# A change to a kernel

A Trainium2 kernel in Tile for eight cores. Each change is traced through the code before it is run; then its result is given, and at the end why.

## The inputs

From the reference program:

~~~python
D_MODEL = 1024
BATCH = 1
SEQ = 256
DEPTH = 2
PLE_DIM = 256
HEAD_DIM = 64
N_HEADS_A = 8
N_HEADS_B = 8
N_KV_B = 2
GQA_REP = N_HEADS_B // N_KV_B
N_HEADS_TOTAL = N_HEADS_A + N_HEADS_B
D_MIX = N_HEADS_TOTAL * HEAD_DIM
DILATED_PATTERNS = ((128, 1), (512, 4), (2048, 16))
Q_BLOCK_A = 128
CMP_BLOCK = 32
CMP_STRIDE = 16
CMP_HIDDEN = 256
SEL_BLOCK = 64
SEL_TOP = 16
N_LOCAL_BLOCKS = 2
WINDOW = 512
Q_BLOCK_B = 64
N_GROUPS = 4
EXPERTS_PER_GROUP = 4
N_EXPERTS = N_GROUPS * EXPERTS_PER_GROUP
D_EXPERT = 512
TOP_K_IN_GROUP = 2
RMS_EPS = 1e-6
NEG = -1e30
FORCE_BONUS = 1e4
A_W = N_HEADS_A * HEAD_DIM
B_Q = N_HEADS_B * HEAD_DIM
B_KV = N_KV_B * HEAD_DIM
B_GATE = N_HEADS_B * 3
SPLITS = (A_W, A_W, A_W, B_Q, B_KV, B_KV, B_KV, B_KV, B_KV, B_KV, B_GATE)
N_IN = sum(SPLITS)
kernel_name = "hybrid_dilated_nsa_hmoe_block"
_drawn_inputs = setup_float32
def setup_float32(seed: int = 0) -> dict:
    key = jax.random.key(0)
    ks = jax.random.split(key, 22)
    f32 = jnp.float32
    nrm = lambda k, shape, fan_in: jax.random.normal(k, shape, f32) * fan_in ** -0.5
    gain = lambda k, shape: 1.0 + 0.02 * jax.random.normal(k, shape, f32)
    return {
        "x": jax.random.normal(ks[0], (BATCH, SEQ, D_MODEL), f32),
        "p": jax.random.normal(ks[1], (DEPTH, BATCH, SEQ, PLE_DIM), f32),
        "attn_norm": gain(ks[2], (DEPTH, D_MODEL)),
        "w_in": nrm(ks[3], (DEPTH, D_MODEL, N_IN), D_MODEL),
        "w_out": nrm(ks[4], (DEPTH, D_MIX, D_MODEL), D_MIX),
        "w_cmp_k1": nrm(ks[5], (DEPTH, CMP_BLOCK * HEAD_DIM, CMP_HIDDEN), CMP_BLOCK * HEAD_DIM),
        "w_cmp_k2": nrm(ks[6], (DEPTH, CMP_HIDDEN, HEAD_DIM), CMP_HIDDEN),
        "w_cmp_v1": nrm(ks[7], (DEPTH, CMP_BLOCK * HEAD_DIM, CMP_HIDDEN), CMP_BLOCK * HEAD_DIM),
        "w_cmp_v2": nrm(ks[8], (DEPTH, CMP_HIDDEN, HEAD_DIM), CMP_HIDDEN),
        "cmp_pos": 0.02 * jax.random.normal(ks[9], (DEPTH, 2, CMP_BLOCK, HEAD_DIM), f32),
        "ffn_norm": gain(ks[10], (DEPTH, D_MODEL)),
        "w_route_group": nrm(ks[11], (DEPTH, D_MODEL, N_GROUPS), D_MODEL),
        "b_route_group": 0.01 * jax.random.normal(ks[12], (DEPTH, N_GROUPS), f32),
        "w_route_expert": nrm(ks[13], (DEPTH, D_MODEL, N_EXPERTS), D_MODEL),
        "b_route_expert": 0.01 * jax.random.normal(ks[14], (DEPTH, N_EXPERTS), f32),
        "w_expert_gate": nrm(ks[15], (DEPTH, N_EXPERTS, D_MODEL, D_EXPERT), D_MODEL),
        "w_expert_up": nrm(ks[16], (DEPTH, N_EXPERTS, D_MODEL, D_EXPERT), D_MODEL),
        "w_expert_down": nrm(ks[17], (DEPTH, N_EXPERTS, D_EXPERT, D_MODEL), D_EXPERT),
        "ple_norm": gain(ks[18], (DEPTH, D_MODEL)),
        "w_ple_gate": nrm(ks[19], (DEPTH, D_MODEL, D_MODEL), D_MODEL),
        "w_ple_proj": nrm(ks[20], (DEPTH, PLE_DIM, D_MODEL), PLE_DIM),
        "final_norm": gain(ks[21], (D_MODEL,)),
    }
def setup_float32(seed=0):
    import zlib
    import numpy as np
    out = dict(_drawn_inputs(seed))
    spreads = {}
    factors = {'cmp_pos': 4.191,
     'b_route_group': 4.126,
     'b_route_expert': 5.626,
     'ple_norm': 23.866,
     'final_norm': 7.496}
    for name, (base, spread) in spreads.items():
        noise = np.random.default_rng([zlib.crc32(name.encode()), seed]).standard_normal(out[name].shape)
        drawn = base * np.exp(spread * noise) if base else spread * noise
        out[name] = jnp.asarray(drawn.astype(out[name].dtype))
    for name, factor in factors.items():
        out[name] = (out[name] * factor).astype(out[name].dtype)
    return out
def setup_inputs():
    return {k: jnp.asarray(v).astype(jnp.bfloat16) for k, v in setup_float32(0).items()}
~~~

## The kernel

This version passes the check below. Parts that the changes do not touch are left out, as marked.

~~~python
import numpy as np
from concourse import mybir
import concourse.bass as bass
BF = mybir.dt.bfloat16
F32 = mybir.dt.float32
ACT = mybir.ActivationFunctionType
ALU = mybir.AluOpType
AX = mybir.AxisListType
GR = [list(range(8))]
EN = mybir.EngineType
NEG = -1e30
EPS = 1e-6
def input_shard_spec():
    ax = ("core_a", "core_b", "hbm")
    return {
        "w_out": (None, None, ax),
        "w_expert_gate": (None, ax, None, None),
        "w_expert_up": (None, ax, None, None),
        "w_expert_down": (None, ax, None, None),
        "w_ple_gate": (None, None, ax),
        "w_ple_proj": (None, None, ax),
        "ffn_norm": (None, ax),
        "ple_norm": (None, ax),
        "final_norm": (ax,),
        "w_cmp_k1": (None, ("core_b", "hbm"), None),
        "w_cmp_v1": (None, ("core_b", "hbm"), None),
        "cmp_pos": (None, None, ("core_b", "hbm"), None),
        "w_route_group": (None, ax, None),
        "w_route_expert": (None, ax, None),
# ... lines 30 to 49 left out
def kernel(tc, ins, outs):
    nc = tc.nc
    V, S, T, G = nc.vector, nc.scalar, nc.tensor, nc.gpsimd
    tab = nc.inline_tensor(_tables(), name="bias_tables")
    idn = nc.inline_tensor(np.eye(128, dtype=np.float32), name="identity_table")
    tri_iota = np.concatenate([np.triu(np.ones((128, 128), np.float32), 1),
                               np.broadcast_to(np.arange(64, dtype=np.float32) - 1000.0, (128, 64))], 1)
    trt = nc.inline_tensor(np.ascontiguousarray(tri_iota), name="before_table")
    NW = 643
    with tc.sbuf_pool(name="w", bufs=1) as wp, tc.sbuf_pool(name="act", bufs=2) as ap, \
            tc.sbuf_pool(name="small", bufs=2) as sp, tc.psum_pool(name="ps", bufs=1) as pp:
        pid = nc.sync.partition_id()
        grp = pid // 4
        vpid = nc.vector.partition_id()
        vgrp = vpid // 4
        vsub = vpid % 4
        psub = nc.tensor.partition_id() % 4
        def psum(shape, dt=F32, tag="mm", bufs=4):
            return pp.tile(shape, dt, name=tag, tag=tag, bufs=bufs)
        DEP = mybir.DependencyInfo(mybir.DependencyClass.Sync, mybir.DependencyReason.DATA)
        issued = []
        def ld(out, in_, small=False):
            d = nc.sync.dma_start(out=out, in_=in_)
            if small:
                return
            for g in gate:
                tc.add_manual_dep(d.ins, g.ins.name, DEP, reason="load pacing")
            if depth[0] and len(issued) >= depth[0]:
                tc.add_manual_dep(d.ins, issued[-depth[0]].ins.name, DEP, reason="load pacing")
            issued.append(d)
# ... lines 80 to 82 left out
        def pump(g, us):
            gate[:] = [g]
            while todo and us > 0:
                c, f = todo.pop(0)
                us -= c
                f()
            gate[:] = []
        W = [wp.tile([128, 8, NW], BF, name=f"win{l}", tag=f"win{l}") for l in range(2)]
        wi = ins["w_in"]
        WSRC = [(2048, 64, grp), (2176, 64, grp), (0, 64, pid), (1536, 64, pid), (512, 64, pid), (2304, 64, grp),
                (2560, 64, grp), (1024, 64, pid), (2432, 64, grp), (2688, 64, grp), (2816, 3, pid)]
        def win_items(l):
            o, r = 0, []
            for base, n, who in WSRC:
                def f(o=o, n=n, base=base, who=who):
                    ld(W[l][:, :, o:o + n], wi[l, :, bass.ds(base + n * who, n)].rearrange("(k p) n -> p k n", p=128))
                r.append((0.73, f))
                o += n
            return r
        cw, wo, ew, pw = {}, {}, {}, {}
        for l in range(2):
            for i in range(2):
                cw[l, i] = (wp.tile([128, 4, 256], BF, name=f"c1_{l}_{i}"), wp.tile([128, 2, 64], BF, name=f"c2_{l}_{i}"))
            wo[l] = wp.tile([128, 8, 128], BF, name=f"wo{l}")
            for e in range(2):
                if (l, e) != (1, 1):
                    ew[l, e] = [wp.tile([128, 8, 512], BF, name=f"eg{l}{e}", tag=f"eg{l}{e}"),
                                wp.tile([128, 8, 512], BF, name=f"eu{l}{e}", tag=f"eu{l}{e}"),
                                wp.tile([128, 4, 1024], BF, name=f"ed{l}{e}")]
            pw[l] = (wp.tile([128, 8, 128], BF, name=f"pg{l}"), wp.tile([128, 2, 128], BF, name=f"pr{l}"),
                     wp.tile([128, 2, 256], BF, name=f"pt{l}"))
        def cmp_items(l):
            r = []
            for i, (n1, n2) in enumerate((("w_cmp_k1", "w_cmp_k2"), ("w_cmp_v1", "w_cmp_v2"))):
                r.append((0.8, lambda i=i, n1=n1: ld(cw[l, i][0][:], ins[n1][l].rearrange("(j p) n -> p j n", p=128))))
                r.append((0.2, lambda i=i, n2=n2: ld(cw[l, i][1][:], ins[n2][l].rearrange("(m p) n -> p m n", p=128))))
            return r
        def wout_items(l):
            return [(0.73, lambda hh=hh: ld(wo[l][hh * 64:(hh + 1) * 64, :, :],
                                            ins["w_out"][l, hh * 512:(hh + 1) * 512, :].rearrange("(k p) n -> p k n", p=64)))
                    for hh in range(2)]
        def exp_items(l):
            r = []
            for e in range(2):
                for j, nm in enumerate(("w_expert_gate", "w_expert_up", "w_expert_down")):
                    src = ins[nm][l, e].rearrange("(k p) n -> p k n", p=128)
                    half = 2 if j < 2 else 1
                    for q in range(4):
                        r.append((0.8, lambda e=e, j=j, src=src, q=q, half=half:
                                  ld(ew[l, e][j][:, q * half:(q + 1) * half, :], src[:, q * half:(q + 1) * half, :])))
            return r
        def ple_items(l):
            return [(1.46, lambda: ld(pw[l][0][:], ins["w_ple_gate"][l].rearrange("(k p) n -> p k n", p=128))),
                    (0.36, lambda: ld(pw[l][1][:], ins["w_ple_proj"][l].rearrange("(k p) n -> p k n", p=128))),
                    (0.36, lambda: ld(pw[l][2][:], ins["p"][l, 0].rearrange("(h p) n -> p h n", p=128)))]
        xt = ap.tile([128, 2, 1024], BF, name="xt", tag="oall", bufs=1)
        for h in range(2):
            ld(xt[:, h, :], ins["x"][0, h * 128:(h + 1) * 128, :])
        ident = wp.tile([128, 128], F32, name="ident")
        nc.scalar.dma_start(out=ident[:], in_=idn[:, :])
        vec = wp.tile([16, 128], BF, name="vec")
        nc.scalar.dma_start(out=vec[0:8, :], in_=ins["attn_norm"][0].rearrange("(k p) -> k p", p=128))
        nc.scalar.dma_start(out=vec[8:10, :], in_=ins["ffn_norm"][:, :])
        nc.scalar.dma_start(out=vec[10:12, :], in_=ins["ple_norm"][:, :])
        posr = wp.tile([16, 128], BF, name="posr")
        nc.scalar.dma_start(out=posr[:], in_=ins["cmp_pos"].rearrange("l i (j a) d -> (l i j) (a d)", a=2))
        awake = sp.tile([128, 2], F32, name="awake", bufs=1)
        V.memset(awake[:], 0.0)
        S.activation(awake[:], awake[:], ACT.Tanh)
        cits = cmp_items(0)
        cits[0][1]()
        cits[2][1]()
        vec1 = wp.tile([1, 128], BF, name="vec1")
        ld(vec1[:], ins["attn_norm"][1:2, bass.ds(128 * pid, 128)], small=True)
        bt = wp.tile([128, 828], F32, name="bt")
        xo = wp.tile([128, 2, 128], BF, name="xo")
        fgb = wp.tile([128, 3, 128], BF, name="fgb")
        wrb = wp.tile([128, 2, 20], BF, name="wrb")
        rbias = wp.tile([128, 2, 20], BF, name="rbias")
        tio = wp.tile([128, 192], F32, name="tio")
        tri, iota = tio[:, 0:128], tio[:, 128:192]
        depth[0] = 4
        its = win_items(0)
        table = [(1.26, lambda: ld(bt[:], tab[bass.ds(pid * 128, 128), :]))]
        its = its[:6] + table + its[6:7] + its[10:] + its[7:10] + [cits[1], cits[3]]
        for c, f in its:
            f()
        ld(xo[:], ins["x"][0, :, bass.ds(128 * pid, 128)].rearrange("(h p) n -> p h n", p=128))
        for c, f in wout_items(0):
            f()
        ld(wrb[:, :, 0:4], ins["w_route_group"].rearrange("l p c -> p l c"), small=True)
        ld(wrb[:, :, 4:20], ins["w_route_expert"].rearrange("l p c -> p l c"), small=True)
        ld(fgb[:, 2, :], ins["final_norm"][:].unsqueeze(0).to_broadcast([128, 128]), small=True)
        ld(fgb[:, 0:2, :], ins["ffn_norm"][:, :].unsqueeze(0).to_broadcast([128, 2, 128]), small=True)
        exi = exp_items(0)
        for c, f in exi[:4]:
            f()
        ld(rbias[:, :, 0:4], ins["b_route_group"][:, :].unsqueeze(0).to_broadcast([128, 2, 4]), small=True)
        ld(rbias[:, :, 4:20], ins["b_route_expert"][:, :].unsqueeze(0).to_broadcast([128, 2, 16]), small=True)
        ld(tio[:], trt[:, :], small=True)
        for c, f in exi[4:] + ple_items(0):
            f()
        depth[0] = 0
        w1 = win_items(1)
        c1 = cmp_items(1)
        todo += w1[:2] + [c1[0], c1[2]] + w1[2:7] + w1[10:] + w1[7:10] + [c1[1], c1[3]] + wout_items(1) + exp_items(1) + ple_items(1)
        identb = wp.tile([128, 128], BF, name="identb")
        V.tensor_copy(identb[:], ident[:])
        ones = wp.tile([128, 128], BF, name="ones")
        V.memset(ones[:], 1.0)
        nhalf = wp.tile([128, 2], F32, name="nhalf")
        V.memset(nhalf[:], -0.5)
        vps = psum([128, 16], BF, tag="bc", bufs=1)
        T.transpose(vps[:, 0:12], vec[0:12, :], identb[0:12, 0:12])
        vecs = wp.tile([128, 13], F32, name="vecs")
        V.tensor_scalar_mul(vecs[:, 0:8], vps[:, 0:8], 32.0)
        wrg = wp.tile([128, 2, 20], F32, name="wrg")
        bA, bB = bt[:, 0:384], bt[:, 384:768]
        bC = bt[:, 768:798].rearrange("p (h c) -> p h c", h=2)
        vC = bt[:, 798:828].rearrange("p (h c) -> p h c", h=2)
        ssum = sp.tile([128, 2], F32, name="ssum")
        junk = ap.tile([128, 1024], BF, name="junk", bufs=1)
        junk2 = ap.tile([128, 1024], F32, name="junk2", tag="xs", bufs=1)
        V.tensor_tensor_reduce(junk2[:], xt[:, 0, :], xt[:, 0, :], 1.0, 0.0, ALU.mult, ALU.add, ssum[:, 0:1])
        S.activation(junk[:], xt[:, 1, :], ACT.Square, accum_out=ssum[:, 1:2])
        V.tensor_scalar_add(ssum[:], ssum[:], 1024 * EPS)
        hT = ap.tile([128, 8, 256], BF, name="hT0", tag="every", bufs=1)
        for k in range(8):
            ps = psum([128, 256], BF)
            for h in range(2):
                T.transpose(ps[:, h * 128:(h + 1) * 128], xt[:, h, k * 128:(k + 1) * 128], identb[:])
            if k < 5:
                V.tensor_scalar_mul(hT[:, k, :], ps[:], vecs[:, k:k + 1])
            else:
                S.activation(hT[:, k, :], ps[:], ACT.Copy, scale=vecs[:, k:k + 1])
        V.tensor_scalar_mul(vecs[:, 8:11], vps[:, 8:11], 32.0)
        V.tensor_scalar_mul(vecs[:, 11:12], vps[:, 11:12], 16.0)
        T.transpose(vps[:, 12:13], vec1[:], identb[0:1, 0:1])
        V.tensor_scalar_mul(vecs[:, 12:13], vps[:, 12:13], 32.0)
        pps = psum([128, 64], BF)
        T.transpose(pps[:, 0:16], posr[:], identb[0:16, 0:16])
        pos = wp.tile([128, 4, 4], BF, name="pos")
        V.tensor_copy(pos[:], pps[:, 0:16].rearrange("p (c j) -> p c j", c=4))
        def own_x():
            ps = psum([128, 256], BF)
            for h in range(2):
                T.transpose(ps[:, h * 128:(h + 1) * 128], xo[:, h, :], identb[:])
            xT = ap.tile([128, 256], F32, name="xT")
            V.tensor_copy(xT[:], ps[:])
            return xT
        trib = wp.tile([128, 128], BF, name="trib")
        def warm(src, n, tag="o", bufs=1, after=None):
            wps = psum([128, 256], F32, tag=tag, bufs=bufs)
            for i in range(n):
                m = T.matmul(wps[:], src[:, 0:128], src[:, 0:256], start=True, stop=True)
                if after is not None and i == 0:
                    tc.add_manual_dep(m.ins, after.ins.name, DEP, reason="keep PE's clock up")
        def rstd_of(ss):
            r = sp.tile([128, 2], F32, name="rstd")
            marks["pow"] = G.tensor_tensor(r[:], ss, nhalf[:], ALU.pow)
            return r
        def rowbc(cols, first=None):
            ps = psum([128, 256], F32, tag="bc", bufs=1)
            for h in range(2):
                T.matmul(ps[:, h * 128:(h + 1) * 128], cols[:, h:h + 1].to_broadcast([128, 128]), ident[:],
                         start=True, stop=True)
            o = ap.tile([128, 256], F32, name="rb")
            if first:
                first(ps)
            S.copy(o[:], ps[:])
            return o
        def gather(dst, src, pattern):
            with tc.collective(replica_groups=GR, shared_outs=[dst[:]], sems=1) as cc:
                (recv,) = cc.sems
                if pattern == "ag":
                    inc = cc.remote_dma_broadcast_einops(dst[:], src[:], remote_sem=recv, repeat="R p f -> S p R f")
                else:
                    inc = cc.remote_dma_broadcast_einops(dst[:], src[:], remote_sem=recv, rearrange="R p S f -> S p R f")
                cc.wait_inc(recv, inc, acquire=[dst[:]])
        H3 = ((0, 128), (128, 384))
        class Softmax:
            def __init__(self, q, k, p0, nbias):
                self.nbias = nbias
                self.ps = ps = psum([128, 384], F32)
                T.matmul(ps[:, 0:128], q[p0:p0 + 64, 0:128], k[p0:p0 + 64, 0:128], start=True, stop=True)
                T.matmul(ps[:, 128:384], q[p0:p0 + 64, 128:256], k[p0:p0 + 64, 0:256], start=True, stop=True)
            def maxes(self):
                self.sb = sb = ap.tile([128, 384], F32, name="sc", bufs=3)
                self.mx = mx = sp.tile([128, 2], F32, name="mx")
                for h, (a, b) in enumerate(H3):
                    V.tensor_tensor_reduce(sb[:, a:b], self.ps[:, a:b], self.nbias[:, a:b], 1.0, 3e38, ALU.add, ALU.min,
                                           mx[:, h:h + 1])
            def exps(self):
                self.P = P = ap.tile([128, 384], BF, name="P", bufs=3)
                self.den = den = sp.tile([128, 2], F32, name="den")
                for h, (a, b) in enumerate(H3):
                    S.activation(P[:, a:b], self.sb[:, a:b], ACT.Exp, bias=self.mx[:, h:h + 1], scale=-1.0,
                                 accum_out=den[:, h:h + 1])
            def scale(self):
                for h, (a, b) in enumerate(H3):
                    V.tensor_scalar_mul(self.P[:, a:b], self.P[:, a:b], self.den[:, h:h + 1])
            def turn(self, copy):
                pt = psum([128, 384], BF, tag="tp", bufs=2)
                for b in range(3):
                    T.transpose(pt[:, b * 128:(b + 1) * 128], self.P[:, b * 128:(b + 1) * 128], identb[:])
                self.PT = PT = ap.tile([128, 384], BF, name="PT", bufs=3)
                copy(PT[:], pt[:])
                return PT
        def attention(l, hT, rs, w, proj):
            pkv = psum([128, 15, 8], F32)
            for k in range(8):
                T.matmul(pkv[:], w[:, k, 0:128],
                         hT[:, k, 0:256].rearrange("p (c s) -> p c s", s=8)[:, bass.ds(psub, 15, 2), :],
                         start=(k == 0), stop=(k == 7))
            rbs = sp.tile([128, 15, 8], F32, name="rbs", bufs=2)
            def own_blocks(rbp):
                V.tensor_copy(rbs[:], rbp[:, 0:256].rearrange("p (c s) -> p c s", s=8)[:, bass.ds(vsub, 15, 2), :])
            rb = rowbc(rs, own_blocks)
            psq = proj(128, 128)
            blk = ap.tile([128, 2, 4, 15], BF, name="blk")
            kv = sp.tile([128, 2, 15, 4], F32, name="kv", bufs=2)
# ... lines 304 to 311 left out
            qT = ap.tile([128, 256], BF, name="qT")
# ... lines 313 to 319 left out
            hp = sp.tile([128, 60], F32, name="hp", bufs=2)
            marks["hp"] = S.copy(hp[:], hid[:].rearrange("p a b c -> p (a b c)"))
            hall = sp.tile([128, 8, 60], F32, name="hall", bufs=1)
            gather(hall, hp, "ag")
            kT = ap.tile([128, 256], BF, name="kT")
            V.tensor_mul(kT[:], psk[:], rb[:])
            A = Softmax(qT, kT, 0, bA)
            B = Softmax(qT, kT, 64, bB)
# ... lines 328 to 332 left out
            kw = ap.tile([128, 256], BF, name="kw")
            V.tensor_mul(kw[64:128, :], psw[0:64, :], rb[0:64, :])
            vt = ap.tile([128, 2, 192], BF, name="vt")
            gt = sp.tile([128, 2, 3], F32, name="gt")
            hrs = sp.tile([128, 2], F32, name="hrs")
            G.tensor_scalar_mul(hrs[:], rs[:], 0.5)
            hs = sp.tile([128, 60], F32, name="hs", bufs=2)
            hu = sp.tile([128, 60], F32, name="hu", bufs=2)
            marks["c", l] = V.tensor_reduce(hs[:], hall[:, bass.ds(vgrp * 4, 4), :].rearrange("p r c -> p c r"), AX.X, ALU.add)
            if l == 1:
                pump(marks["hp"], 7.4)
            V.scalar_tensor_tensor(hu[:], hs[:], 0.044715, hs[:], ALU.mult, ALU.mult)
            V.scalar_tensor_tensor(hu[:], hu[:], 1.0, hs[:], ALU.add, ALU.mult)
            S.activation(hu[:], hu[:], ACT.Tanh, scale=0.7978845608028654)
            C = Softmax(qT, kw, 64, bB)
            V.reciprocal(A.den[:], A.den[:])
            A.scale()
            vps = []
            def vproj(h):
                ps = psum([128, 195], F32)
                vps.append(ps)
                for k in range(8):
                    T.matmul(ps[:], hT[:, k, h * 128:(h + 1) * 128], w[:, k, 448:643], start=(k == 0), stop=(k == 7))
            def gate(h):
                S.activation(gt[:, h, :], vps[h][:, 192:195], ACT.Tanh, scale=hrs[:, h:h + 1])
            hg = sp.tile([128, 2, 2, 15], BF, name="hg", bufs=2)
            V.scalar_tensor_tensor(hg[:].rearrange("p a b c -> p (a b c)"), hu[:], 1.0, hs[:], ALU.add, ALU.mult)
# ... lines 360 to 362 left out
            if l == 1:
                warm(qT, 3)
            kvc = psum([128, 192], F32)
            for m in range(2):
                T.matmul(kvc[64:128, 0:15], cw[l, 0][1][:, m, :], hg[:, 0, m, :], start=(m == 0), stop=(m == 1))
            kcmp = sp.tile([128, 15], BF, name="kcmp")
            V.tensor_scalar_mul(kcmp[64:128, :], kvc[64:128, 0:15], -0.5)
            PA = A.turn(V.tensor_copy)
            scp = psum([128, 2, 15], F32, tag="bc", bufs=1)
            for h in range(2):
                T.matmul(scp[:, h, :], qT[64:128, h * 128:(h + 1) * 128], kcmp[64:128, :], start=True, stop=True)
# ... lines 374 to 376 left out
            for m in range(2):
                T.matmul(kvc2[0:15, 0:64], hg[:, 1, m, :], cw[l, 1][1][:, m, :], start=(m == 0), stop=(m == 1))
            warm(qT, 4)
            cs = sp.tile([128, 2, 15], F32, name="cs")
            cmx = sp.tile([128, 2], F32, name="cmx")
            cden = sp.tile([128, 2], F32, name="cden")
# ... lines 383 to 389 left out
            for h in range(2):
                S.activation(vt[:, h, :], vps[h][:, 0:192], ACT.Copy, scale=rs[:, h:h + 1])
            V.tensor_reduce(cden[:], cs[:], AX.X, ALU.add)
            V.tensor_mul(cs[:], cs[:], vC)
# ... lines 394 to 397 left out
            V.tensor_mul(cden[:], cden[:], gt[:, :, 0])
            B.scale()
            pc = sp.tile([128, 2, 15], BF, name="pc")
            V.tensor_mul(pc[:], cs[:], cden[:].unsqueeze(2).to_broadcast([128, 2, 15]))
            C.scale()
            vcmp = sp.tile([128, 64], BF, name="vcmp")
            S.activation(vcmp[0:15, :], kvc2[0:15, 0:64], ACT.Copy, scale=0.5)
            PS = B.turn(S.copy)
            pcp = psum([128, 256], BF, tag="tp", bufs=2)
            for h in range(2):
                T.transpose(pcp[0:15, h * 128:(h + 1) * 128], pc[:, h, :], identb[:])
            ops = psum([128, 256], F32, tag="o", bufs=1)
            T.matmul(ops[0:64, :], vt[:, 0, 0:64], PA[:, 0:256], start=True, stop=False, skip_group_check=True)
            T.matmul(ops[0:64, 128:256], vt[:, 1, 0:64], PA[:, 256:384], start=False, stop=True, skip_group_check=True)
            pcT = sp.tile([128, 256], BF, name="pcT")
            V.tensor_copy(pcT[0:15, :], pcp[0:15, :])
            PW = C.turn(V.tensor_copy)
            T.matmul(ops[64:128, :], vt[:, 0, 64:128], PS[:, 0:256], start=True, stop=False, skip_group_check=True)
            T.matmul(ops[64:128, 128:256], vt[:, 1, 64:128], PS[:, 256:384], start=False, stop=False, skip_group_check=True)
            T.matmul(ops[64:128, :], vcmp[0:15, :], pcT[0:15, :], start=False, stop=False, skip_group_check=True)
            T.matmul(ops[64:128, :], vt[:, 0, 128:192], PW[:, 0:256], start=False, stop=False, skip_group_check=True)
            T.matmul(ops[64:128, 128:256], vt[:, 1, 128:192], PW[:, 256:384], start=False, stop=True, skip_group_check=True)
            return ops
        def mixing(l, hT, ssum, xT):
            w = W[l]
            rs = rstd_of(ssum)
            def proj(c0, n):
                ps = psum([128, 256], F32)
                for k in range(8):
                    T.matmul(ps[0:n, :], w[:, k, c0:c0 + n], hT[:, k, 0:256], start=(k == 0), stop=(k == 7))
                return ps
            with tc.manual_schedule(engines={EN.PE, EN.DVE, EN.Activation}):
                ops = attention(l, hT, rs, w, proj)
                xT = xT()
                oT = ap.tile([128, 256], BF, name="oT")
                marks["oT"] = S.copy(oT[:], ops[:])
                warm(oT, 10 if l else 15)
                if l == 0:
                    V.tensor_scalar_mul(fgb[:], fgb[:], 32.0)
                    for i in range(2):
                        V.tensor_scalar_mul(wrg[:, i, :], wrb[:, i, :], vecs[:, 8 + i:9 + i])
                    V.tensor_copy(trib[:], tri)
            oall = ap.tile([128, 8, 256], BF, name="oall", tag="oall", bufs=1)
            gather(oall, oT, "ag")
            ps = psum([128, 256], F32)
            for k in range(8):
                mm = T.matmul(ps[:], wo[l][:, k, :], oall[:, k, :], start=(k == 0), stop=(k == 7))
                if k == 0:
                    marks["o", l] = mm
            if l == 1:
                pump(marks["oT"], 3.0)
            x1 = ap.tile([128, 256], F32, name="x1")
            V.tensor_add(x1[:], ps[:], xT[:])
            return x1
        def norm_gather(x, gcol, meanwhile=None):
            pl = ap.tile([128, 130], F32, name="pl2")
            S.activation(pl[:, 0:128].bitcast(BF), x[:], ACT.Copy, scale=vecs[:, gcol:gcol + 1])
            sq = ap.tile([128, 256], BF, name="sq")
            V.tensor_mul(sq[:], x[:], x[:])
            ps = psum([128, 2], F32, tag="bc", bufs=1)
            for h in range(2):
                marks["ss"] = T.matmul(ps[:, h:h + 1], sq[:, h * 128:(h + 1) * 128], ones[:, 0:1], start=True, stop=True)
            marks["pl"] = V.tensor_scalar_add(pl[:, 128:], ps[:], 128 * EPS)
            every = ap.tile([128, 8, 130], F32, name="every2", tag="every", bufs=1)
            if meanwhile:
                with tc.issue_after(marks["ss"].ins):
                    meanwhile()
            warm(sq, 5 if meanwhile else 14)
            gather(every, pl, "ag")
            sums = sp.tile([128, 2], F32, name="sums2")
            marks["n"] = V.tensor_reduce(sums[:], every[:, :, 128:].rearrange("p r c -> p c r"), AX.X, ALU.add)
            return every[:].bitcast(BF), sums
        ppl, ye_mark = {}, []
        def ple_prep(l):
            g, pr, pt = pw[l]
            pTs = ap.tile([128, 2, 256], BF, name=f"pTs{l}", bufs=1)
            for k in range(2):
                ps = psum([128, 256], BF, tag="tp", bufs=2)
                for h in range(2):
                    T.transpose(ps[:, h * 128:(h + 1) * 128], pt[:, h, k * 128:(k + 1) * 128], identb[:])
                V.tensor_copy(pTs[:, k, :], ps[:])
            ps = psum([128, 256], F32)
            if l == 0:
                for k in range(2):
                    T.matmul(ps[:], pr[:, k, :], pTs[:, k, :], start=(k == 0), stop=(k == 1))
            else:
                for h in range(2):
                    for k in range(2):
                        T.matmul(ps[:, h * 128:(h + 1) * 128], pTs[:, k, h * 128:(h + 1) * 128], pr[:, k, :],
                                 start=(k == 0), stop=(k == 1))
            o = ap.tile([128, 256], F32, name=f"pp{l}", bufs=1)
            V.tensor_scalar_mul(o[:], ps[:], 0.5)
            ppl[l] = o
        def moe(l, x1):
            sq = ap.tile([128, 256], BF, name="sq")
            S.activation(sq[:], x1[:], ACT.Square)
            ps = psum([128, 2, 21], F32, tag="bc", bufs=1)
            pst = psum([128, 2, 128], F32)
            pls = ap.tile([128, 42], F32, name="pls", bufs=1)
            evs = ap.tile([128, 8, 42], F32, name="evs", bufs=1)
            plb = ap.tile([128, 256], BF, name="plb", bufs=1)
            with tc.manual_schedule(engines={EN.PE, EN.DVE}):
                for h in range(2):
                    T.matmul(ps[:, h, 0:20], x1[:, h * 128:(h + 1) * 128], wrg[:, l, :], start=True, stop=True)
                for h in range(2):
                    T.matmul(ps[:, h, 20:21], sq[:, h * 128:(h + 1) * 128], ones[:, 0:1], start=True, stop=True)
                T.transpose(pst[:, 0, :], x1[:, 0:128], ident[:])
                T.transpose(pst[:, 1, :], x1[:, 128:256], ident[:])
                V.tensor_scalar_add(pls[:], ps[:].rearrange("p h c -> p (h c)"), 128 * EPS)
                marks["plb"] = V.tensor_mul(plb[:].rearrange("p (h c) -> p h c", h=2), pst[:],
                             fgb[:, l, :].unsqueeze(1).to_broadcast([128, 2, 128]))
            evb = ap.tile([128, 8, 256], BF, name="evb", tag="every", bufs=1)
            with tc.collective(replica_groups=GR, shared_outs=[evs[:], evb[:]], sems=2) as cc:
# ... lines 511 to 514 left out
                sums = sp.tile([128, 2, 21], F32, name="sums42")
                V.tensor_reduce(sums[:, :, 20], evs[:].rearrange("p r (h c) -> p h c r", h=2)[:, :, 20, :], AX.X, ALU.add)
                rs = rstd_of(sums[:, :, 20])
                marks["x", l] = V.tensor_reduce(sums[:, :, 0:20],
                                                evs[:].rearrange("p r (h c) -> p h c r", h=2)[:, :, 0:20, :], AX.X, ALU.add)
                with tc.issue_after(marks["pow"].ins):
                    cc.wait_inc(got_b, inc_b, acquire=[evb[:]])
            warm(plb, 16 if l else 22)
            if l == 1:
                pump(marks["plb"], 1e9)
            xs = ap.tile([128, 8, 256], BF, name="xs", bufs=1)
            for q in range(2):
                for h in range(2):
                    part = (slice(None), slice(q * 4, q * 4 + 4), slice(h * 128, h * 128 + 128))
                    if q + h < 2:
                        S.activation(xs[part], evb[part], ACT.Copy, scale=rs[:, h:h + 1])
            lg = sp.tile([128, 2, 20], F32, name="lg")
            for h in range(2):
                V.scalar_tensor_tensor(lg[:, h, :], sums[:, h, 0:20], rs[:, h:h + 1], rbias[:, l, :], ALU.mult, ALU.add)
            gl, el = lg[:, :, 0:4], lg[:, :, 4:20]
            gm = sp.tile([128, 2], F32, name="gm")
            V.tensor_reduce(gm[:], gl, AX.X, ALU.max)
            oh = sp.tile([128, 2, 4], F32, name="oh")
            V.tensor_tensor(oh[:], gl, gm[:].unsqueeze(2).to_broadcast([128, 2, 4]), ALU.is_lt)
            em = sp.tile([128, 2, 16], F32, name="em")
# ... lines 540 to 542 left out
            m8 = sp.tile([128, 2, 8], F32, name="m8")
            for h in range(2):
                V.max(m8[:, h, :], em[:, h, :])
            mk = sp.tile([128, 2, 16], BF, name="mk")
            V.tensor_tensor(mk[:], em[:], m8[:, :, 1:2].to_broadcast([128, 2, 16]), ALU.is_ge)
            ge = sp.tile([128, 2, 4], F32, name="ge")
            V.tensor_sub(ge[:], gl, gm[:].unsqueeze(2).to_broadcast([128, 2, 4]))
            S.activation(ge[:], ge[:], ACT.Exp)
            cps = psum([128, 3, 16], F32, tag="bc", bufs=1)
            T.matmul(cps[:, 0, :], trib[:], mk[:, 0, :], start=True, stop=True)
            T.matmul(cps[:, 1, :], ones[:], mk[:, 0, :], start=True, stop=False)
            T.matmul(cps[:, 1, :], trib[:], mk[:, 1, :], start=False, stop=True)
            T.matmul(cps[:, 2, :], ones[:], mk[:, 0, :], start=True, stop=False)
            cnt = T.matmul(cps[:, 2, :], ones[:], mk[:, 1, :], start=False, stop=True)
            warm(plb, 4, after=cnt)
            own = bass.ds(vpid * 2, 2)
            so = sp.tile([128, 2, 2], F32, name="so")
            V.scalar_tensor_tensor(so[:], mk[:, :, own], -1000.0, cps[:, 0:2, own], ALU.mult, ALU.add)
            def onehot(so):
                Pg = ap.tile([128, 2, 128], BF, name="Pg")
                marks["Pg"] = V.tensor_tensor(Pg[:].rearrange("p h (e s) -> p h e s", e=2),
                                iota.unsqueeze(1).unsqueeze(1).to_broadcast([128, 2, 2, 64]),
                                so[:].unsqueeze(3).to_broadcast([128, 2, 2, 64]), ALU.is_equal)
                return Pg
            def experts(Pg):
                he = ap.tile([128, 8, 128], BF, name="he", bufs=1)
                for q in range(4):
# ... lines 570 to 574 left out
                    if q % 2:
                        S.copy(he[:, q * 2:q * 2 + 2, :], ps[:])
                    else:
                        marks["he"] = V.tensor_copy(he[:, q * 2:q * 2 + 2, :], ps[:])
                return he
            def gates():
                gs = sp.tile([128, 2], F32, name="gs")
                V.tensor_reduce(gs[:], ge[:], AX.X, ALU.add)
                dm = sp.tile([128, 2], F32, name="dm")
                V.tensor_sub(dm[:], m8[:, :, 1], m8[:, :, 0])
                S.activation(dm[:], dm[:], ACT.Exp)
                w1 = sp.tile([128, 2], F32, name="w1")
# ... lines 587 to 589 left out
                w2 = sp.tile([128, 2], F32, name="w2")
                V.tensor_mul(w2[:], w1[:], dm[:])
                V.tensor_sub(w1[:], w1[:], w2[:])
                go = sp.tile([128, 2, 2], F32, name="go")
# ... lines 594 to 597 left out
            def scatter_table(Pg, go):
                Ps = ap.tile([128, 2, 128], BF, name="Ps")
                V.tensor_mul(Ps[:].rearrange("p h (e s) -> p h e s", e=2), Pg[:].rearrange("p h (e s) -> p h e s", e=2),
                             go[:].unsqueeze(3).to_broadcast([128, 2, 2, 64]))
                ps = psum([128, 256], BF, tag="tp", bufs=2)
                for h in range(2):
                    T.transpose(ps[:, h * 128:(h + 1) * 128], Ps[:, h, :], identb[:])
                PsT = ap.tile([128, 256], BF, name="PsT")
                V.tensor_copy(PsT[:], ps[:])
                allT = ap.tile([128, 8, 256], BF, name="allT", tag=tags[0], bufs=1)
                gather(allT, PsT, "ag")
                return allT
            tags = ["oall", "yr"]
            def ffn(he):
# ... lines 612 to 623 left out
                for e in range(2):
                    wg, wu, wd = ew[l, e]
                    gu = gus[e]
                    th = ap.tile([128, 4, 64], F32, name="th", bufs=2)
                    S.activation(th[:], gu[:, 0], ACT.Tanh, scale=0.5)
                    sg = ap.tile([128, 4, 64], F32, name="sg")
                    V.scalar_tensor_tensor(sg[:], th[:], 1.0, gu[:, 0], ALU.add, ALU.mult)
                    a = ap.tile([128, 4, 64], BF, name="a")
# ... lines 632 to 636 left out
                ye = ap.tile([128, 1024], BF, name="ye")
                V.tensor_copy(ye[:, 0:512], dn[0][:])
                marks["ye"] = S.copy(ye[:, 512:], dn[1][:])
                warm(plb, 9 if l else 16, after=marks["dn"])
                yr = ap.tile([128, 8, 128], BF, name="yr", tag=tags[1], bufs=1)
                gather(yr, ye[:].rearrange("p (s f) -> p s f", s=8), "a2a")
                return yr, ye
            def combine(yr, allT, dst):
                ps = psum([128, 256], F32)
                for r in range(8):
                    mm = marks["cb"] = T.matmul(ps[:], yr[:, r, :], allT[:, r, :], start=(r == 0), stop=(r == 7))
                    if r == 0:
                        marks.setdefault(("y", l), mm)
                V.tensor_add(dst[:], ps[:], x1[:])
            def overflow_pass(sl):
# ... lines 652 to 660 left out
                a = ap.tile([128, 512], BF, name="ao", bufs=1)
                for c in range(2):
                    cc = slice(c * 256, c * 256 + 256)
                    th = ap.tile([128, 256], F32, name="tho", tag="th", bufs=2)
                    S.activation(th[:], gu[0][:, cc], ACT.Tanh, scale=0.5)
                    V.scalar_tensor_tensor(th[:], th[:], 1.0, gu[0][:, cc], ALU.add, ALU.mult)
                    V.tensor_mul(a[:, cc], th[:], gu[1][:, cc])
                tp = psum([128, 512], BF, tag="tp", bufs=2)
                for m in range(4):
                    T.transpose(tp[:, m * 128:(m + 1) * 128], a[:, m * 128:(m + 1) * 128], identb[:])
                aT = ap.tile([128, 4, 128], BF, name="aTo", bufs=1)
                V.tensor_copy(aT[:].rearrange("p m s -> p (m s)"), tp[:])
                y = ap.tile([128, 1024], BF, name="yo", tag="ye")
                for q in range(2):
# ... lines 675 to 681 left out
                yr = ap.tile([128, 8, 128], BF, name="yr", tag=tags[1], bufs=1)
                gather(yr, y[:].rearrange("p (s f) -> p s f", s=8), "a2a")
                combine(yr, table, x1)
            Pg = onehot(so)
            with tc.issue_after(marks["Pg"].ins):
                V.tensor_scalar_mul(xs[:, 4:8, 128:256], evb[:, 4:8, 128:256], rs[:, 1:2])
            he = experts(Pg)
            top = sp.tile([128, 1], F32, name="top")
            V.tensor_reduce(top[:], cps[:, 2, :], AX.X, ALU.max)
            topi = sp.tile([128, 1], mybir.dt.int32, name="topi")
            V.tensor_copy(topi[:], top[:])
            busiest = nc.values_load(topi[0:1, 0:1], min_val=0, max_val=256)
            with tc.issue_after(marks["he"].ins):
                go = gates()
                allT = scatter_table(Pg, go)
# ... lines 697 to 700 left out
            with tc.If(busiest > 64):
                tags[:] = ["oall2", "yr2"]
                sl = sp.tile([128, 2, 2], F32, name="sl", bufs=1)
# ... lines 704 to 707 left out
            x2 = ap.tile([128, 256], F32, name="x2")
            combine(yr, allT, x2)
            warm(plb, 4, after=marks["cb"])
            return x2
        x1 = mixing(0, hT, ssum[:], own_x)
        x2 = moe(0, x1)
        pump(ye_mark[0], 2.8)
        xp = ap.tile([128, 256], F32, name="xp", bufs=1)
        def prep0():
            ple_prep(0)
            V.tensor_add(xp[:], x2[:], ppl[0][:])
# ... lines 719 to 721 left out
        ps = psum([128, 256], F32)
        rs = rstd_of(sums[:])
        with tc.manual_schedule(engines={EN.PE}):
            for k in range(8):
                mm = T.matmul(ps[:], pw[0][0][:, k, :], every[:, k, 0:256], start=(k == 0), stop=(k == 7))
            rb = rowbc(rs)
            warm(every.rearrange("p k c -> p (k c)"), 8)
        z = ap.tile([128, 256], F32, name="z", bufs=1)
        V.tensor_mul(z[:], ps[:], rb[:])
        S.activation(z[:], z[:], ACT.Tanh, scale=0.5)
        V.tensor_mul(z[:], z[:], ppT[:])
        x3 = ap.tile([128, 256], F32, name="x3")
        V.tensor_add(x3[:], z[:], xp[:])
        every, sums = norm_gather(x3, 12)
        ew[1, 1] = [wp.tile([128, 8, 512], BF, name="eg11", tag="eg00"), wp.tile([128, 8, 512], BF, name="eu11", tag="eu00"),
                    wp.tile([128, 4, 1024], BF, name="ed11", tag="win0")]
        pump(marks["pl"], 4.8)
        x1 = mixing(1, every, sums[:], lambda: x3)
        x2 = moe(1, x1)
        x2t = psum([128, 256], F32)
        xp = ap.tile([128, 256], F32, name="xp", bufs=1)
        def prep1():
            ple_prep(1)
            for h in range(2):
                T.transpose(x2t[:, h * 128:(h + 1) * 128], x2[:, h * 128:(h + 1) * 128], ident[:])
            V.tensor_add(xp[:], x2t[:], ppl[1][:])
        every, sums = norm_gather(x2, 11, prep1)
        pp1 = ppl[1]
        rs = rstd_of(sums[:])
        z = ap.tile([128, 256], F32, name="z", bufs=1)
        pss = [psum([128, 128], F32) for _ in range(2)]
        for h in range(2):
            for k in range(8):
                T.matmul(pss[h][:], every[:, k, h * 128:(h + 1) * 128], pw[1][0][:, k, :], start=(k == 0), stop=(k == 7))
        for h in range(2):
            S.activation(z[:, h * 128:(h + 1) * 128], pss[h][:], ACT.Tanh, scale=rs[:, h:h + 1])
        fp = ap.tile([128, 130], F32, name="fp")
        for h in range(2):
            zh = z[:, h * 128:(h + 1) * 128]
            V.tensor_mul(zh, zh, pp1[:, h * 128:(h + 1) * 128])
            V.tensor_add(zh, zh, xp[:, h * 128:(h + 1) * 128])
            S.activation(junk[:, 0:128], zh, ACT.Square, accum_out=fp[:, 128 + h:129 + h])
            V.tensor_mul(fp[:, 0:128].bitcast(BF)[:, h * 128:(h + 1) * 128], zh, fgb[:, 2, :])
        fin = ap.tile([128, 8, 130], F32, name="fin", tag="every", bufs=1)
        gather(fin, fp, "ag")
        sums = sp.tile([128, 2], F32, name="fsum")
        half = sp.tile([128, 2, 4], F32, name="fhalf")
        for h in range(2):
            V.tensor_tensor_reduce(half[:, h, :], fin[:, 0:4, 128 + h], fin[:, 4:8, 128 + h], 1.0, 1024 * EPS, ALU.add, ALU.add,
                                   sums[:, h:h + 1])
        rs = rstd_of(sums[:])
        ob = ap.tile([128, 2, 1024], BF, name="ob", tag="ob", bufs=1)
        for h in range(2):
            V.tensor_scalar_mul(ob[:, h, :].rearrange("p (r c) -> p r c", r=8), fin[:].bitcast(BF)[:, :, h * 128:(h + 1) * 128], rs[:, h:h + 1])
            nc.sync.dma_start(out=outs[0][0, h * 128:(h + 1) * 128, :], in_=ob[:, h, :])
~~~

## The check

Each version is built for the chip and then run in the instruction-level simulator with its race detector on. The run must end, and the outputs must be finite and agree with the reference within bounds. A version can fail by a data race, a semaphore race, a deadlock, NaN or inf, wrong values, a read of memory that it has not written, or a refusal by the build. The simulator fills memory that was never written with NaN and refuses most reads of bytes that still belong to an earlier tile. Tile gives a tile its slot at its first write; tiles of one tag take their slots in the order in which the code first writes them, while other ready work may be reordered; a deadlock over slots is found when the kernel is built.

## Change 1, to the kernel above

~~~diff
--- before.py
+++ after.py
@@ -136,24 +136,19 @@
                     (0.36, lambda: ld(pw[l][1][:], ins["w_ple_proj"][l].rearrange("(k p) n -> p k n", p=128))),
                     (0.36, lambda: ld(pw[l][2][:], ins["p"][l, 0].rearrange("(h p) n -> p h n", p=128)))]
         xt = ap.tile([128, 2, 1024], BF, name="xt", tag="oall", bufs=1)
-        for h in range(2):
-            ld(xt[:, h, :], ins["x"][0, h * 128:(h + 1) * 128, :])
-        ident = wp.tile([128, 128], F32, name="ident")
-        nc.scalar.dma_start(out=ident[:], in_=idn[:, :])
-        vec = wp.tile([16, 128], BF, name="vec")
-        nc.scalar.dma_start(out=vec[0:8, :], in_=ins["attn_norm"][0].rearrange("(k p) -> k p", p=128))
-        nc.scalar.dma_start(out=vec[8:10, :], in_=ins["ffn_norm"][:, :])
-        nc.scalar.dma_start(out=vec[10:12, :], in_=ins["ple_norm"][:, :])
-        posr = wp.tile([16, 128], BF, name="posr")
-        nc.scalar.dma_start(out=posr[:], in_=ins["cmp_pos"].rearrange("l i (j a) d -> (l i j) (a d)", a=2))
-        awake = sp.tile([128, 2], F32, name="awake", bufs=1)
-        V.memset(awake[:], 0.0)
-        S.activation(awake[:], awake[:], ACT.Tanh)
+        ld(xt[:, 0, :], ins["x"][0, 0:128, :])
         cits = cmp_items(0)
         cits[0][1]()
         cits[2][1]()
-        vec1 = wp.tile([1, 128], BF, name="vec1")
-        ld(vec1[:], ins["attn_norm"][1:2, bass.ds(128 * pid, 128)], small=True)
+        ident = wp.tile([128, 128], F32, name="ident")
+        nc.scalar.dma_start(out=ident[:], in_=idn[:, :])
+        nc.scalar.dma_start(out=xt[:, 1, :], in_=ins["x"][0, 128:256, :])
+        vec = wp.tile([96, 128], BF, name="vec")
+        nc.scalar.dma_start(out=vec[0:8, :], in_=ins["attn_norm"][0].rearrange("(k p) -> k p", p=128))
+        posr = wp.tile([16, 128], BF, name="posr")
+        nc.scalar.dma_start(out=posr[:], in_=ins["cmp_pos"].rearrange("l i (j a) d -> (l i j) (a d)", a=2))
+        nc.scalar.dma_start(out=vec[32:34, :], in_=ins["ffn_norm"][:, :])
+        nc.scalar.dma_start(out=vec[34:36, :], in_=ins["ple_norm"][:, :])
         bt = wp.tile([128, 828], F32, name="bt")
         xo = wp.tile([128, 2, 128], BF, name="xo")
         fgb = wp.tile([128, 3, 128], BF, name="fgb")
@@ -167,6 +162,7 @@
         its = its[:6] + table + its[6:7] + its[10:] + its[7:10] + [cits[1], cits[3]]
         for c, f in its:
             f()
+        ld(vec[64:65, :], ins["attn_norm"][1:2, bass.ds(128 * pid, 128)], small=True)
         ld(xo[:], ins["x"][0, :, bass.ds(128 * pid, 128)].rearrange("(h p) n -> p h n", p=128))
         for c, f in wout_items(0):
             f()
@@ -193,7 +189,7 @@
         nhalf = wp.tile([128, 2], F32, name="nhalf")
         V.memset(nhalf[:], -0.5)
         vps = psum([128, 16], BF, tag="bc", bufs=1)
-        T.transpose(vps[:, 0:12], vec[0:12, :], identb[0:12, 0:12])
+        T.transpose(vps[:, 0:8], vec[0:8, :], identb[0:8, 0:8])
         vecs = wp.tile([128, 13], F32, name="vecs")
         V.tensor_scalar_mul(vecs[:, 0:8], vps[:, 0:8], 32.0)
         wrg = wp.tile([128, 2, 20], F32, name="wrg")
@@ -215,14 +211,16 @@
                 V.tensor_scalar_mul(hT[:, k, :], ps[:], vecs[:, k:k + 1])
             else:
                 S.activation(hT[:, k, :], ps[:], ACT.Copy, scale=vecs[:, k:k + 1])
-        V.tensor_scalar_mul(vecs[:, 8:11], vps[:, 8:11], 32.0)
-        V.tensor_scalar_mul(vecs[:, 11:12], vps[:, 11:12], 16.0)
-        T.transpose(vps[:, 12:13], vec1[:], identb[0:1, 0:1])
-        V.tensor_scalar_mul(vecs[:, 12:13], vps[:, 12:13], 32.0)
         pps = psum([128, 64], BF)
         T.transpose(pps[:, 0:16], posr[:], identb[0:16, 0:16])
         pos = wp.tile([128, 4, 4], BF, name="pos")
         V.tensor_copy(pos[:], pps[:, 0:16].rearrange("p (c j) -> p c j", c=4))
+        def norm_columns():
+            vp = psum([128, 8], BF, tag="bc", bufs=1)
+            T.transpose(vp[:, 0:4], vec[32:36, :], identb[32:36, 32:36])
+            T.transpose(vp[:, 4:5], vec[64:65, :], identb[64:65, 64:65])
+            for a, b, f in ((8, 11, 32.0), (11, 12, 16.0), (12, 13, 32.0)):
+                V.tensor_scalar_mul(vecs[:, a:b], vp[:, a - 8:b - 8], f)
         def own_x():
             ps = psum([128, 256], BF)
             for h in range(2):
@@ -431,8 +429,9 @@
                 xT = xT()
                 oT = ap.tile([128, 256], BF, name="oT")
                 marks["oT"] = S.copy(oT[:], ops[:])
-                warm(oT, 10 if l else 15)
+                warm(oT, 10 if l else 13)
                 if l == 0:
+                    norm_columns()
                     V.tensor_scalar_mul(fgb[:], fgb[:], 32.0)
                     for i in range(2):
                         V.tensor_scalar_mul(wrg[:, i, :], wrb[:, i, :], vecs[:, 8 + i:9 + i])
@@ -748,16 +747,16 @@
         every, sums = norm_gather(x2, 11, prep1)
         pp1 = ppl[1]
         rs = rstd_of(sums[:])
-        z = ap.tile([128, 256], F32, name="z", bufs=1)
+        zs = [ap.tile([128, 128], F32, name=f"zf{h}", tag="z" if h else "sc", bufs=1 if h else 3) for h in range(2)]
         pss = [psum([128, 128], F32) for _ in range(2)]
         for h in range(2):
             for k in range(8):
                 T.matmul(pss[h][:], every[:, k, h * 128:(h + 1) * 128], pw[1][0][:, k, :], start=(k == 0), stop=(k == 7))
         for h in range(2):
-            S.activation(z[:, h * 128:(h + 1) * 128], pss[h][:], ACT.Tanh, scale=rs[:, h:h + 1])
+            S.activation(zs[h][:], pss[h][:], ACT.Tanh, scale=rs[:, h:h + 1])
         fp = ap.tile([128, 130], F32, name="fp")
         for h in range(2):
-            zh = z[:, h * 128:(h + 1) * 128]
+            zh = zs[h][:]
             V.tensor_mul(zh, zh, pp1[:, h * 128:(h + 1) * 128])
             V.tensor_add(zh, zh, xp[:, h * 128:(h + 1) * 128])
             S.activation(junk[:, 0:128], zh, ACT.Square, accum_out=fp[:, 128 + h:129 + h])
~~~

### Trace

1. The hunks in diff order.
 - Loads: `xt[:, 1, :]` moves from `ld` on sync to `nc.scalar.dma_start`. `vec` grows from 16 to 96 partitions. ffn_norm goes to rows 32:34, ple_norm to 34:36, and attn_norm[1] to row 64. `awake` and `vec1` are removed.
 - `ld(vec[64:65, :], ...)` comes after the layer 0 window items, small.
 - The first `vps` transpose covers 8 columns instead of 12.
 - The scaling of `vecs[:, 8:13]` moves into `norm_columns`, with a new PSUM tile `vp`, tag "bc", bufs=1.
 - In `mixing`, layer 0: warm 15 becomes 13, and `norm_columns()` is called inside the manual schedule.
 - Tail: `z` [128,256] becomes `zs[0]` (tag "sc", bufs 3) and `zs[1]` (tag "z", bufs 1), each [128,128] F32.

2. Loads. Is each half of `xt` still written before it is read? `ld(xt[:, 0, :], ins["x"][0, 0:128, :])` writes half 0, and the scalar DMA writes half 1 from rows 128:256. Together they cover [128, 2, 1024]. The readers are the reduce on half 0, the Square on half 1 and the transposes; Tile makes each wait for its DMA. The halves are disjoint bytes, so order between the two queues is not needed.

3. Does the pacing index still hold? `issued` now has xt0, cits[0], cits[2], which is 3 entries where it had 4. The first window item meets `len(issued) >= depth[0]` as 3 >= 4, false, so no dependency is added. The second has 4 entries and takes `issued[-4]`, xt0. A middle item takes the load four back, and so does the last. No index is out of range and every edge points backwards.

4. Removed names. `awake` was written by the memset and read only by its own Tanh; it fed no result. `vec1` was read only by the removed transpose. No wait or tile of the printed lines still names either.

5. `vec` rows. Reads are `vec[0:8, :]`, `vec[32:36, :]` and `vec[64:65, :]`. The writers are attn_norm[0] in 0:8, ffn_norm in 32:34, ple_norm in 34:36, and the pid slice in row 64. The gaps 8:32, 36:64 and 65:96 are never read, so no NaN fill reaches a transpose. The free size stays 256 bytes per partition.

6. Column mapping. `vp[:, 0:4]` gets rows 32..35, that is ffn0, ffn1, ple0, ple1; `vp[:, 4:5]` gets attn1. Trip 1 (8, 11, 32.0) reads vp 0:3. Trip 2 (11, 12, 16.0) reads 3:4. Trip 3 (12, 13, 32.0) reads 4:5. These are the old meanings and factors of columns 8..12.

7. First reads. `vecs[:, 8 + i:9 + i]` feeds `wrg` after `norm_columns()` on the same DVE stream, under Tile's dependencies. `vecs` columns 11 and 12 are read by the printed `norm_gather` calls, after layer 0 mixing. Lines 719 to 721 are left out. Within attention, no printed line reads columns 8..12.

8. Transpose operands. `identb[32:36, 32:36]` is a 4x4 identity block at start partition 32, matching `vec[32:36, :]`. `identb[64:65, 64:65]` is a 1 at partition 64, matching row 64. Both starts are legal row positions. The bf16 odd count writes columns 4 and 5 as one word, zeroing column 5, which nobody reads; column 4 begins at byte 8, a word boundary.

9. Can `vp` wait forever for the "bc" slot? Before it come the shortened `vps` (its reader is the multiply into `vecs[:, 0:8]`), the `rowbc` tile and `scp`. Their printed readers are earlier in the manual order; `scp`'s reads fall in lines left out, still ahead of `norm_columns` in the written order. After it comes the moe `ps`, whose write needs, for the slot, only the three multiplies of step 6. No cycle shows.

10. Now the two writes into `vp` themselves: `T.transpose(vp[:, 0:4], vec[32:36, :], ...)` followed by `T.transpose(vp[:, 4:5], vec[64:65, :], ...)`. The first contracts over 4 partitions starting at 32, so it occupies row tile 32..63. The second contracts over 1 partition at 64, row tile 64..95. Both outputs are 128 partitions of one tile, one bank, all four quadrants. Is anything keeping them apart in time? They are adjacent on PE, with no semaphore and no reader in between; the DVE multiplies come after both.

11. Queue order is the only order. The Trainium skill, on its PSUM page, states that different row tiles may not access one PSUM bank at the same time, that software must synchronise them, and that two TensorE writes from different row tiles of one tiling mode into one bank and quadrant raise the collision. Its TensorE page has matmuls in distinct row groups running concurrently, starts about 4 ns apart. Both instructions here use a 32-row tile and write 128 output partitions, so the condition is met. Tile's own dependency handling gives two TensorE instructions queue order only, which is not enough across row tiles.

12. Was this present before? The old `vps` transposes read `vec[0:12, :]` and `vec1[:]`, both starting at partition 0: one row tile. `Softmax` A (p0=0) and B (p0=64) write separate `psum` tiles. The `ops` matmul with `vcmp[0:15, :]` shares rows 0..31 with its 128-row neighbours, so it does not sit on a disjoint row tile. The new pair is therefore the first of the printed lines with disjoint row tiles in one bank and no wait between them.

13. Could the columns being disjoint (0:4 against 4:5) save it? The conflict is per bank and quadrant, not per address, so it does not. Could the late DMA of row 64 separate them? That load is issued long before the attention ends; it has normally landed by then and orders nothing after the first transpose.

14. Tail. `zs[0]` needs 512 bytes in tag "sc", whose Softmax tiles need 1536 and whose layer 1 readers are done. `zs[1]` fits tag "z", whose last user was the layer 0 `z`, consumed into `x3`. Each `zh` is fully written by its Tanh before the multiplies, then Square and the multiply into `fp` read it. Values are unchanged.

15. Weighing. Loads, column mapping, slots and the tail close. The remaining fault is the pair in `norm_columns`: two PE writes from row tiles 32 and 64 into the one bank of `vp`, with nothing but issue order. The forecast is a PSUM bank conflict reported there; the doubt is whether such short transposes are seen to overlap.

Verdict before the run: it fails with a data race (chance of passing: 32 in 100).

### Result

The version failed with a data race.

~~~text
concourse.bass_interp.WorkerRaceCondition: Worker process crashed during simulation: 2 (exit code 1), 4 (exit code 1), 5 (exit code 1), 6 (exit code 1), 7 (exit code 1), 8 (exit code 1)
Worker 2 raised bass_rust.PsumBankConflict: PSUM bank conflict (core 1): PE WRITE(bc_512) and the earlier PE WRITE(bc_512) both use PSUM bank 0, partitions 0-31, and nothing orders them: the earlier instruction is PE instruction #266 and engine PE is only synchronized with PE instructions through #234. PSUM collision: two Tensor Engine matmuls from different row tiles (stationary operands at SBUF partitions 32 and 64, tiling mode 32x128) write the same PSUM bank quadrant (partitions 0-127 and 0-127) without ordering. The PE array runs different row tiles of one tiling mode concurrently; on trn [cut]
Prior Instruction I-513 :  PE Matmult out=[dt.bfloat16@bc_512_set:[[8, 128], [1, 4]]] in=[dt.bfloat16@identb_210_set+4128:[[128, 4], [1, 4]], dt.bfloat16@vec_146_set+4096:[[128, 4], [1, 128]]] start_tensor_calc=True stop_tensor_calc=True is_transpose=True tile_size=(32, 128) tile_position=(32, 0) ldweights=False  layer=timed_kernel
Current Instruction I-514 :  PE Matmult out=[dt.bfloat16@bc_512_set+4:[[8, 128], [1, 1]]] in=[dt.bfloat16@identb_210_set+8256:[[128, 1], [1, 1]], dt.bfloat16@vec_146_set+8192:[[128, 1], [1, 128]]] start_tensor_calc=True stop_tensor_calc=True is_transpose=True tile_size=(32, 128) tile_position=(64, 0) ldweights=False  update:S[PE_88]+=15 layer=timed_kernel
Prior Instruction Traceback:
File "kernel.py", line 711, in kernel
x1 = mixing(0, hT, ssum[:], own_x)
File "kernel.py", line 434, in mixing
norm_columns()
File "kernel.py", line 220, in norm_columns
T.transpose(vp[:, 0:4], vec[32:36, :], identb[32:36, 32:36])
~~~

## Trying a fix

Steps 10 and 11 found this. Core 1's `bc_512` is `vp`: I-513 reads `vec[32:36, :]` at partition 32, and I-514, the current instruction, reads `vec[64:65, :]` at 64. Rows 32:37 put all five vectors in one row tile.

~~~diff
--- before.py
+++ after.py
@@ -163,5 +163,5 @@
         for c, f in its:
             f()
-        ld(vec[64:65, :], ins["attn_norm"][1:2, bass.ds(128 * pid, 128)], small=True)
+        ld(vec[36:37, :], ins["attn_norm"][1:2, bass.ds(128 * pid, 128)], small=True)
         ld(xo[:], ins["x"][0, :, bass.ds(128 * pid, 128)].rearrange("(h p) n -> p h n", p=128))
         for c, f in wout_items(0):
@@ -218,6 +218,5 @@
         def norm_columns():
             vp = psum([128, 8], BF, tag="bc", bufs=1)
-            T.transpose(vp[:, 0:4], vec[32:36, :], identb[32:36, 32:36])
-            T.transpose(vp[:, 4:5], vec[64:65, :], identb[64:65, 64:65])
+            T.transpose(vp[:, 0:5], vec[32:37, :], identb[32:37, 32:37])
             for a, b, f in ((8, 11, 32.0), (11, 12, 16.0), (12, 13, 32.0)):
                 V.tensor_scalar_mul(vecs[:, a:b], vp[:, a - 8:b - 8], f)
~~~

One transpose now writes `vp[:, 0:5]` from row tile 32, so no second row tile writes `vp`. Row 36 was unused and is loaded before the read; columns 0 to 4 keep their meaning. The odd count of five may zero column 5, inside the eight allocated and never read. The tail's slots and anything behind the first error remain the doubt, a modest one. Chance of passing: 88 in 100.

The patched version passed the check.

The run confirms that one transpose from rows 32 to 36 clears the report and keeps the outputs within bounds; the patched version was not run on a chip. It cures the fault, because the second row tile is gone. It gives up the separate transpose: all five columns now wait for the row 36 load. By the same argument five rows at 64 to 68 should serve as well, which was not run. Zeroing of column 5 was not tested alone.

## Why change 1 failed

The Trainium skill's PSUM page decides the case: different row tiles of one tiling mode may not write one bank and quadrant unsynchronised, even at disjoint columns. Before the change, `vec[0:12, :]` and `vec1[:]` both started at partition 0, in one row tile. A chip may be exposed too: the page reports error 1004 at 4 or more fp32 columns, or silently wrong sums at 1-2, for such matmul pairs.

The trace in hindsight. The forecast was right. Steps 10 and 11 decided it, and they hold, as does step 13's refusal of disjoint columns as a defence. Recounted: 3 entries in `issued` before the first window item, byte 8 for column 4, 512 bytes against 1536 in tag "sc". Step 9 rested partly on left-out readers of `scp`, and step 7 on left-out lines for column 10. Step 13's "it has normally landed by then" was a guess, though nothing hung on it. The failing run settles step 15's doubt whether the checker reports such short transposes. The patched version keeps the tail and all load hunks but the row of one load, and the whole passes in the simulator; no hunk was tested alone.

To carry over. When rows of a transposed or multiplied operand move to other start partitions, list the TensorE writes into the same PSUM bank, adjacent or not, that no wait keeps apart, each with its row tile and the quadrants it writes. Two writes from different row tiles of one tiling mode into one bank and quadrant need separate banks or quadrants, a real wait or an explicit drain, even at disjoint columns; where the rows are free to move, put them in one row tile.
